# A change to a kernel

A Trainium2 kernel in Tile for eight cores. Each change is traced through the code before it is run; then its result is given, and at the end why.

## The reference

~~~python
import jax, jax.numpy as jnp
from jax import lax
import numpy as np
D_MODEL = 1024
BATCH = 1
SEQ = 1024
DEPTH = 1
CHUNK = 64
RET_HEADS = 4
RET_QK_DIM = 256
RET_V_DIM = 256
RET_QK = RET_HEADS * RET_QK_DIM
RET_V = RET_HEADS * RET_V_DIM
POOL_WINDOWS = (2, 4, 8, 16)
POOL_GROUPS = 4
POOL_GROUP_DIM = 256
POOL_WIDTH = POOL_GROUPS * POOL_GROUP_DIM
N_BRANCH = 2
IN_WIDTH = 2 * RET_QK + 2 * RET_V + POOL_WIDTH + N_BRANCH * D_MODEL
D_FF = 2816
ROPE_BASE = 10000.0
NORM_EPS = 1e-6
FFN_RES_WEIGHT = 0.5
kernel_name = "hybrid_retention_pool_macaron"
def rmsnorm(x, g):
    xf = x.astype(jnp.float32)
    y = xf * lax.rsqrt(jnp.mean(xf * xf, axis=-1, keepdims=True) + NORM_EPS)
    return (y * g.astype(jnp.float32)).astype(x.dtype)
def swiglu_ffn(x, w_in, w_out):
    gate, up = jnp.split(x @ w_in, 2, axis=-1)
    return (jax.nn.silu(gate) * up) @ w_out
def rotary(x):
    s, d = x.shape[1], x.shape[-1]
    half = d // 2
    inv_freq = ROPE_BASE ** (-jnp.arange(half, dtype=jnp.float32) / half)
    ang = jnp.arange(s, dtype=jnp.float32)[:, None] * inv_freq[None, :]
    cos = jnp.cos(ang)[None, :, None, :].astype(x.dtype)
    sin = jnp.sin(ang)[None, :, None, :].astype(x.dtype)
    x1, x2 = x[..., :half], x[..., half:]
    return jnp.concatenate([x1 * cos - x2 * sin, x1 * sin + x2 * cos], axis=-1)
def retention(q, k, v):
    b, s, h, dk = q.shape
    dv = v.shape[-1]
    nc = s // CHUNK
    log_gamma = jnp.log(1.0 - 2.0 ** (-5.0 - jnp.arange(h, dtype=jnp.float32)))
    idx = jnp.arange(CHUNK, dtype=jnp.float32)
    inner_decay = jnp.exp(log_gamma[:, None, None] * jnp.abs(idx[:, None] - idx[None, :]))
    q_decay = jnp.exp(log_gamma[None, :] * (idx[:, None] + 1.0))
    k_decay = jnp.exp(log_gamma[None, :] * (CHUNK - 1.0 - idx[:, None]))
    chunk_decay = jnp.exp(log_gamma * CHUNK)
    qc = q.reshape(b, nc, CHUNK, h, dk)
    kc = k.reshape(b, nc, CHUNK, h, dk)
    vc = v.reshape(b, nc, CHUNK, h, dv)
    scores = jnp.einsum("bnchd,bnshd->bnhcs", qc, kc) * inner_decay[None, None]
    inner = jnp.einsum("bnhcs,bnshe->bnche", scores, vc)
    def step(state, inp):
        q_i, k_i, v_i = inp
        cross = jnp.einsum("bchd,bhde->bche", q_i * q_decay[None, :, :, None], state)
        new_state = state * chunk_decay[None, :, None, None] + jnp.einsum(
            "bchd,bche->bhde", k_i * k_decay[None, :, :, None], v_i)
        return new_state, cross
    state0 = jnp.zeros((b, h, dk, dv), jnp.float32)
    xs = (qc.transpose(1, 0, 2, 3, 4), kc.transpose(1, 0, 2, 3, 4), vc.transpose(1, 0, 2, 3, 4))
    _, cross = lax.scan(step, state0, xs)
    out = inner + cross.transpose(1, 0, 2, 3, 4)
    return out.reshape(b, s, h, dv)
def multiscale_pool(p, w_group, scale):
    b, s, _ = p.shape
    pf = p.astype(jnp.float32).reshape(b, s, POOL_GROUPS, POOL_GROUP_DIM)
    cs = jnp.concatenate([jnp.zeros((b, 1, POOL_GROUPS, POOL_GROUP_DIM), jnp.float32),
                          jnp.cumsum(pf, axis=1)], axis=1)
    t = jnp.arange(s, dtype=jnp.float32)
    outs = []
    for g, w in enumerate(POOL_WINDOWS):
        cs_g = cs[:, :, g]
        shifted = jnp.pad(cs_g[:, : s + 1 - w], ((0, 0), (w - 1, 0), (0, 0)))
        count = jnp.minimum(t + 1.0, float(w))[None, :, None]
        outs.append((cs_g[:, 1:] - shifted) / count - pf[:, :, g])
    pooled = jnp.stack(outs, axis=2)
    mixed = jnp.einsum("bsgc,gcd->bsgd", pooled, w_group.astype(jnp.float32))
    return (mixed.reshape(b, s, POOL_WIDTH) * scale.astype(jnp.float32)).astype(p.dtype)
def setup_float32(seed: int = 0) -> dict:
    key = jax.random.key(0)
    ks = jax.random.split(key, 20)
    f32 = jnp.float32
    def nrm(k, shape, fan_in):
        return jax.random.normal(k, shape, f32) * (fan_in ** -0.5)
    def gain(k, shape):
        return 1.0 + 0.02 * jax.random.normal(k, shape, f32)
    return {
        "x": jax.random.normal(ks[0], (BATCH, SEQ, D_MODEL), f32),
        "norm_ffn1": gain(ks[1], (DEPTH, D_MODEL)),
        "ffn1_w_in": nrm(ks[2], (DEPTH, D_MODEL, 2 * D_FF), D_MODEL),
        "ffn1_w_out": nrm(ks[3], (DEPTH, D_FF, D_MODEL), D_FF),
        "norm_mix": gain(ks[4], (DEPTH, D_MODEL)),
        "w_in": nrm(ks[5], (DEPTH, D_MODEL, IN_WIDTH), D_MODEL),
        "gate_bias": 0.02 * jax.random.normal(ks[6], (DEPTH, N_BRANCH, D_MODEL), f32),
        "pool_w": nrm(ks[7], (DEPTH, POOL_GROUPS, POOL_GROUP_DIM, POOL_GROUP_DIM), POOL_GROUP_DIM),
        "pool_scale": gain(ks[8], (DEPTH, POOL_WIDTH)),
        "w_ret_up": nrm(ks[9], (DEPTH, RET_V, D_MODEL), RET_V),
        "w_pool_up": nrm(ks[10], (DEPTH, POOL_WIDTH, D_MODEL), POOL_WIDTH),
        "w_out": nrm(ks[11], (DEPTH, D_MODEL, D_MODEL), D_MODEL),
        "norm_ffn2": gain(ks[12], (DEPTH, D_MODEL)),
        "ffn2_w_in": nrm(ks[13], (DEPTH, D_MODEL, 2 * D_FF), D_MODEL),
        "ffn2_w_out": nrm(ks[14], (DEPTH, D_FF, D_MODEL), D_FF),
        "norm_final": gain(ks[15], (D_MODEL,)),
    }
def reference_float32(x, norm_ffn1, ffn1_w_in, ffn1_w_out, norm_mix, w_in, gate_bias, pool_w,
              pool_scale, w_ret_up, w_pool_up, w_out, norm_ffn2, ffn2_w_in, ffn2_w_out,
              norm_final):
    b, s, _ = x.shape
    split_points = [RET_QK, 2 * RET_QK, 2 * RET_QK + RET_V, 2 * RET_QK + 2 * RET_V,
                    2 * RET_QK + 2 * RET_V + POOL_WIDTH]
    h = x
    for l in range(DEPTH):
        h = h + FFN_RES_WEIGHT * swiglu_ffn(rmsnorm(h, norm_ffn1[l]), ffn1_w_in[l], ffn1_w_out[l])
        u = rmsnorm(h, norm_mix[l])
        proj = u @ w_in[l]
        q, k, v, g_ret, p, gates = jnp.split(proj, split_points, axis=-1)
        q = rotary(q.reshape(b, s, RET_HEADS, RET_QK_DIM))
        k = rotary(k.reshape(b, s, RET_HEADS, RET_QK_DIM)) * (RET_QK_DIM ** -0.5)
        v = v.reshape(b, s, RET_HEADS, RET_V_DIM)
        ret = retention(q.astype(jnp.float32), k.astype(jnp.float32), v.astype(jnp.float32))
        ret = ret * lax.rsqrt(jnp.mean(ret * ret, axis=-1, keepdims=True) + NORM_EPS)
        ret = ret.reshape(b, s, RET_V).astype(proj.dtype) * jax.nn.silu(g_ret)
        pool_out = multiscale_pool(p, pool_w[l], pool_scale[l])
        gate = jax.nn.sigmoid(gates.reshape(b, s, N_BRANCH, D_MODEL) + gate_bias[l])
        merged = gate[:, :, 0] * (ret @ w_ret_up[l]) + gate[:, :, 1] * (pool_out @ w_pool_up[l])
        h = h + merged @ w_out[l]
        h = h + FFN_RES_WEIGHT * swiglu_ffn(rmsnorm(h, norm_ffn2[l]), ffn2_w_in[l], ffn2_w_out[l])
    return rmsnorm(h, norm_final)
_drawn_inputs = setup_float32
def setup_float32(seed=0):
    import zlib
    import numpy as np
    out = dict(_drawn_inputs(seed))
    spreads = {}
    factors = {'norm_ffn1': 5.562,
     'norm_mix': 3.919,
     'gate_bias': 8.0,
     'pool_scale': 20.9,
     'norm_ffn2': 21.38,
     'norm_final': 8.187}
    for name, (base, spread) in spreads.items():
        noise = np.random.default_rng([zlib.crc32(name.encode()), seed]).standard_normal(out[name].shape)
        drawn = base * np.exp(spread * noise) if base else spread * noise
        out[name] = __import__('jax').numpy.asarray(drawn.astype(out[name].dtype))
    for name, factor in factors.items():
        out[name] = (out[name] * factor).astype(out[name].dtype)
    return out
def setup_inputs():
    return {k: jnp.asarray(v).astype(jnp.bfloat16) for k, v in setup_float32(0).items()}
def reference(**inputs):
    out = reference_float32(**{k: v.astype(jnp.float32) for k, v in inputs.items()})
    return jax.tree.map(lambda v: v.astype(jnp.bfloat16), out)
~~~

## The kernel

This version passes the check below. Parts that the changes do not touch are left out, as marked.

~~~python
import math
import ml_dtypes
import numpy as np
from concourse import bass, mybir
from concourse.libnrt import PhysicalAddress, logical_to_physical_core_id
from concourse.replica_groups import get_dma_mask_from_physical
BF = mybir.dt.bfloat16
F32 = mybir.dt.float32
ACT = mybir.ActivationFunctionType
ALU = mybir.AluOpType
ENG = mybir.EngineType
D = 1024
T = 256
P = 128
FF = 2816
FH = FF // 2
NJ = FH // P
KD = D // P
EPS = 1e-6
# ... lines 20 to 33 left out
def _tables():
# ... lines 35 to 41 left out
    for r in range(8):
# ... lines 43 to 65 left out
        for g in range(2):
            win = (2, 4, 8, 16)[2 * w + g]
            def band(j_pos, i_pos):
                ig = 256 * t + i_pos
                cnt = np.minimum(ig + 1.0, float(win))
                v = np.where((j_pos <= i_pos) & (j_pos > i_pos - win), 1.0 / cnt, 0.0)
# ... lines 72 to 78 left out
def kernel(tc, ins, outs):
# ... lines 80 to 86 left out
    ident_d = nc.inline_tensor(np.eye(P).astype(ml_dtypes.bfloat16), name="c_ident")
    V, S, PE, G = nc.vector, nc.scalar, nc.tensor, nc.gpsimd
    with (
        tc.tile_pool(name="wts", bufs=1) as wp,
        tc.tile_pool(name="cst", bufs=1) as cp,
        tc.tile_pool(name="per", bufs=1) as pp,
        tc.tile_pool(name="wrk", bufs=2) as kp,
        tc.tile_pool(name="ps", bufs=1, space=bass.MemoryType.PSUM) as psp,
        tc.tile_pool(name="dr", bufs=1, space=bass.MemoryType.DRAM) as dp,
        tc.manual_schedule(engines={ENG.PE, ENG.SP, ENG.Activation, ENG.DVE, ENG.Pool}),
    ):
        def acc():
            return psp.tile([P, 512], F32, name="acc", tag="acc", bufs=6)
        def trp():
            return psp.tile([P, 8, P], BF, name="trp", tag="trp", bufs=2)
        rx = {}
        for nm, shape in (
            ("f1_0", [P, D]), ("f1_1", [P, D]),
            ("st0", [P, D]), ("st1", [P, D]), ("st2", [P, D]),
            ("ph", [P, 512]),
            ("pl", [P, 4, T]), ("rt", [P, 4, T]),
# ... lines 108 to 114 stand in the diff
        pid_sp = nc.sync.partition_id()
        wsp = nc.sync.snap(pid_sp % 2)
# ... lines 117 to 122 stand in the diff
        vrow = lambda nm, pat, **k: ins[nm][:].rearrange(pat, **k)
        G.dma_start(out=vec0[:], in_=vrow("norm_ffn1", "o (c p) -> (o c) p", p=P))
        G.dma_start(out=vec[8:16], in_=vrow("norm_mix", "o (c p) -> (o c) p", p=P))
        G.dma_start(out=vec[16:24], in_=vrow("norm_ffn2", "o (c p) -> (o c) p", p=P))
        G.dma_start(out=vec[24:32], in_=vrow("gate_bias", "o b (c p) -> (o b c) p", p=P))
        G.dma_start(out=vec[32:36], in_=vrow("pool_scale", "o (c p) -> (o c) p", p=P))
        marker = cp.tile([1, 2], F32, name="marker")
        def mark():
            return G.memset(marker[:], 0.0)
        def after(load, trigger):
            tc.add_manual_dep(
                load.ins, trigger.ins.name,
                mybir.DependencyInfo(mybir.DependencyClass.Sync, mybir.DependencyReason.DATA),
                reason="the exchange goes first",
            )
        w1g = {}
        w2t = []
        def load_w1(name, gi, tag, halves=(0, 1)):
            src = ins[name][0].rearrange("(c p) f -> p c f", p=P)
            js = W1_GROUPS[gi]
            n = len(js) * P
            if halves[0] == 0:
                w1g[gi] = wp.tile([P, 2, KD, n], BF, name=f"w1_{gi}", tag=tag)
            t = w1g[gi]
            dmas = []
            for half in halves:
                off = wsp * FH + (half * FF + js[0] * P)
                dmas.append(nc.sync.dma_start(out=t[:, half], in_=src[:, :, bass.ds(off, n)]))
            return dmas[0]
        def load_ffn_out(name, parts=((0, 0, 6), (1, 0, 5))):
            src = ins[name][0].rearrange("(c p) d -> p c d", p=P)
            dmas = []
# ... lines 155 to 161 stand in the diff
        def load_sec(nm, sec, tag):
            t = wp.tile([P, KD, 512], BF, name="ws_" + nm, tag=tag)
            dma = nc.sync.dma_start(
                out=t[:].unsqueeze(2), in_=wis[:, :, bass.ds(wsp + sec, 1), :]
            )
            wsec[nm] = t
            return dma
        wup = {}
        def load_up(nm, key, tag):
            t = wp.tile([P, 2, 4, 512], BF, name="wu_" + nm, tag=tag)
            src = ins[key][0].rearrange("(h c p) e -> p h c e", h=2, p=P)
            dma = nc.sync.dma_start(out=t[:, 0:1], in_=src[:, bass.ds(wsp, 1)])
            nc.sync.dma_start(out=t[:, 1:2], in_=src[:, bass.ds(wsp * (-1) + 1, 1)])
            wup[nm] = t
            return dma
        for gi in range(5):
            load_w1("ffn1_w_in", gi, f"A{gi}")
        w2s = ins["ffn1_w_out"][0].rearrange("(c p) d -> p c d", p=P)
        for gi in range(2):
            w2t.append(wp.tile([P, (6, 5)[gi], D], BF, name=f"w2_{gi}", tag=f"w2_{gi}"))
        for n in range(2):
            for gi, (a, b) in enumerate(((0, 6), (6, 11))):
                cs = slice(n * 512, (n + 1) * 512)
                nc.sync.dma_start(out=w2t[gi][:, :, cs], in_=w2s[:, a:b, cs])
        load_sec("v", 4, "Bv")
        tabs = cp.tile([P, 2, 2, 2, T], BF, name="tabs")
        masks = cp.tile([P, 2, 384], BF, name="masks")
        pb = cp.tile([P, 2, 400], BF, name="pb")
        coef = cp.tile([P, 8], F32, name="coef")
        def load_tables(pairs):
            for dst, src in pairs:
                letters = " ".join("abcdefg"[: len(dst.shape)])
                nc.sync.dma_start(
                    out=dst[:],
                    in_=src[bass.ds(pid_sp, 1)].rearrange(f"o {letters} -> (o a) {letters[2:]}"),
                )
        gfin = cp.tile([P, D], BF, name="gfin")
        ones = cp.tile([P, P], BF, name="ones")
        V.memset(ones[:], 1.0)
        negh = cp.tile([P, 4], F32, name="negh")
        V.memset(negh[:], -0.5)
        inv256 = cp.tile([P, 1], BF, name="inv256")
# ... lines 204 to 210 stand in the diff
            replica_groups=GROUPS,
            shared_outs=[t[:] for t in rx.values()],
            sems=NSEM,
        ) as cc:
            sems = list(cc.sems)
            nxt = [0]
            def route(arm, dst_logical):
                ph = logical_to_physical_core_id(dst_logical, arm.node_id_4)
                pa = PhysicalAddress.from_phys(ph)
                return pa, get_dma_mask_from_physical(arm.pa.phys, ph)
            def take_sem():
                nxt[0] += 1
                return sems[nxt[0] - 1]
            def pair_send(dst, src):
                sem = take_sem()
                for arm in tc.SwitchCoreId([ENG.Pool], n=128):
                    pa, mask = route(arm, arm.logical ^ 1)
                    cc.remote_dma(
                        dst, src, remote_sem=sem, pid=pa.pnc, routing_id=pa.rid,
                        dma_engine_mask=mask,
                    )
                cc.wait_inc(sem, 16, acquire=[dst], expected_ns=0)
            gT = cp.tile([P, 40], F32, name="gT")
            hbias = cp.tile([P, 8], F32, name="hbias")
            def new_ss():
                return kp.tile([P, 4], F32, name="ss", tag="ss", bufs=4)
            def square(h, n, ss):
                junk = kp.tile([P, 512], BF, name="junk", tag="b16", bufs=4)
                S.activation(
                    junk[:], h[:, n * 512:(n + 1) * 512], ACT.Square,
                    scale=1.0 / 32.0, accum_out=ss[:, n:n + 1],
                )
            def square_v(src, init, dst):
                junk = kp.tile([P, 512], BF, name="junk", tag="b16", bufs=4)
                n = src.shape[1]
                V.tensor_tensor_reduce(
                    junk[:, 0:n], src, src, 1.0 / 1024.0, init, ALU.mult, ALU.add, dst
                )
            def inv_pow(ss):
                G.tensor_tensor(ss[:, 3:4], ss[:, 2:3], negh[:, 0:1], ALU.pow)
            def scale(h, ss):
                un = kp.tile([P, D], BF, name="un", tag="un", bufs=1)
                V.tensor_scalar(un[:, 0:512], h[:, 0:512], ss[:, 3:4], None, ALU.mult)
                S.activation(un[:, 512:1024], h[:, 512:1024], ACT.Copy, scale=ss[:, 3:4])
                return un
            def norm_T(un, b, goff, uT, nact=3):
                bs = slice(b * P, (b + 1) * P)
                for q in range(2):
                    pt = trp()
                    for c in range(4):
                        PE.transpose(pt[:, c, :], un[:, (q * 4 + c) * P:(q * 4 + c + 1) * P], ident[:])
                    if q == 0:
                        V.tensor_tensor(
                            uT[:, 0:4, bs], pt[:, 0:4, :],
                            gT[:, goff:goff + 4].unsqueeze(2).to_broadcast([P, 4, P]), ALU.mult,
                        )
                    else:
                        for c in range(nact):
                            S.activation(uT[:, 4 + c, bs], pt[:, c, :], ACT.Copy,
                                         scale=gT[:, goff + 4 + c:goff + 5 + c])
                        for c in range(nact, 4):
                            V.tensor_scalar(uT[:, 4 + c, bs], pt[:, c, :], gT[:, goff + 4 + c:goff + 5 + c],
                                            None, ALU.mult)
            def ffn_half(ps, uT, j, half, t0, n):
                gi = next(i for i, g in enumerate(W1_GROUPS) if j in g)
                jo = (j - W1_GROUPS[gi][0]) * P
                for k in range(KD):
                    PE.matmul(
                        ps[:, half * 256:half * 256 + n],
                        lhsT=w1g[gi][:, half, k, jo:jo + P],
# ... lines 281 to 283 left out
            def ffn_act(ps, actT, j, t0, n):
                sg = kp.tile([P, 256], BF, name="sg", tag="sg", bufs=2)
                S.activation(sg[:, 0:n], ps[:, 0:n], ACT.Silu)
                V.tensor_tensor(actT[:, j, t0:t0 + n], sg[:, 0:n], ps[:, 256:256 + n], ALU.mult)
# ... lines 288 to 293 left out
            def out_mm(lhs, rhs, nk, b, n, ps=None, ks=None):
                bs = slice(b * P, (b + 1) * P)
                ns = slice(n * 512, (n + 1) * 512)
                ps = ps or acc()
                for k in ks or range(nk):
                    PE.matmul(ps[:], lhsT=lhs[:, k, bs], rhs=rhs(k, ns), start=k == 0, stop=k == nk - 1)
                return ps
            def out_evac(ps, n, b, res, hl, sb, whole=False):
                ns = slice(n * 512, (n + 1) * 512)
                copy = S.copy(sb[:, ns], ps[:])
                V.scalar_tensor_tensor(hl[:, ns], ps[:], 0.5, res[:, ns], ALU.mult, ALU.add)
                if not whole:
                    pair_send(rx[f"f1_{b}"][:, ns], sb[:, ns])
                elif n == 1:
                    pair_send(rx[f"f1_{b}"][:], sb[:])
                return copy
            def combine_a(hl, b, ss):
                for n in range(2):
                    ns = slice(n * 512, (n + 1) * 512)
                    V.scalar_tensor_tensor(hl[:, ns], rx[f"f1_{b}"][:, ns], 0.5, hl[:, ns], ALU.mult, ALU.add)
                    square(hl, n, ss)
            def combine(hl, b, n, ss):
                ns = slice(n * 512, (n + 1) * 512)
                V.scalar_tensor_tensor(hl[:, ns], rx[f"f1_{b}"][:, ns], 0.5, hl[:, ns], ALU.mult, ALU.add)
                if n == 0:
                    square(hl, 0, ss)
                else:
                    V.tensor_scalar(ss[:, 1:2], ss[:, 0:1], EPS, None, ALU.add)
                    square_v(hl[:, ns], ss[:, 1:2], ss[:, 2:3])
                    inv_pow(ss)
            def sendbuf():
                return kp.tile([P, D], BF, name="sb", tag="sb", bufs=2)
            w2k = lambda k, ns: w2t[0][:, k, ns] if k < 6 else w2t[1][:, k - 6, ns]
            wps = acc()
            def warm_up(n):
                for i in range(n):
                    PE.matmul(wps[:], lhsT=warm[:, 0:P], rhs=warm[:], start=True, stop=True)
            warm_up(6)
            xss = [new_ss(), new_ss()]
            uT1 = pp.tile([P, KD, T], BF, name="uT1", tag="uT", bufs=2)
            vt = trp()
            PE.transpose(vt[:, 0, 0:8], vec0[:], ident[0:8, 0:8])
            warm_up(2)
            for b in range(2):
                square(xin[:, b], 0, xss[b])
                square_v(xin[:, b, 512:1024], EPS, xss[b][:, 1:2])
                if b == 0:
                    V.tensor_tensor(xss[b][:, 2:3], xss[b][:, 0:1], xss[b][:, 1:2], ALU.add)
# ... lines 342 to 349 stand in the diff
                pts = []
# ... lines 351 to 357 stand in the diff
                        uT1[:, c:c + n, bs], pt[:, i:i + n, :],
                        gT[:, c:c + n].unsqueeze(2).to_broadcast([P, n, P]), ALU.mult,
                    )
                evac(pts[0], 0, 0, 1)
                evac(pts[0], 1, 1, 2)
                for i in range(3):
                    S.activation(uT1[:, 3 + i, bs], pts[1][:, i, :], ACT.Copy, scale=gT[:, 3 + i:4 + i])
                evac(pts[2], 0, 6, 2)
            dg = diag_x(0)
            V.tensor_tensor(xss[1][:, 2:3], xss[1][:, 0:1], xss[1][:, 1:2], ALU.add)
            inv_pow(xss[1])
            norm_x(0, dg)
            dg = diag_x(1)
            warm_up(1)
            actT = pp.tile([P, NJ, T], BF, name="actT1", tag="actT", bufs=1)
            pss = [acc(), acc()]
            ffn_half(pss[0], uT1, 0, 0, 0, P)
            norm_x(1, dg)
            ffn_half(pss[1], uT1, 1, 0, 0, P)
            for j in range(2):
# ... lines 378 to 382 left out
            PE.transpose(vt[:, 0, 0:36], vec[0:36, :], ident[0:36, 0:36])
            V.tensor_copy(gT[:, 8:36], vt[:, 0, 8:36])
            V.tensor_scalar(hbias[:], vt[:, 0, 24:32], 0.5, None, ALU.mult)
            ffn_in(uT1, actT, range(7, 11), 0, P)
            h1 = [pp.tile([P, D], F32, name=f"h1_{b}", tag=f"h{b}", bufs=1) for b in range(2)]
            uT2 = pp.tile([P, KD, T], BF, name="uT2", tag="uT", bufs=2)
            qT = pp.tile([P, 4, T], BF, name="qT")
            kT = pp.tile([P, 4, T], BF, name="kT", tag="ta")
            vtok = [pp.tile([P, 512], BF, name=f"vtok{b}") for b in range(2)]
            ptok = [pp.tile([P, 512], BF, name=f"ptok{b}") for b in range(2)]
            sb = sendbuf()
            out_evac(out_mm(actT, w2k, NJ, 0, 0), 0, 0, xin[:, 0], h1[0], sb)
            ffn_in(uT1, actT, range(7, 9), P, P)
            out_evac(out_mm(actT, w2k, NJ, 0, 1), 1, 0, xin[:, 0], h1[0], sb)
            after(load_sec("p", 8, "Bp"), mark())
            load_sec("k", 2, "Bk")
            load_tables(((tabs, tabs_d),))
            ss = new_ss()
            combine(h1[0], 0, 0, ss)
            ffn_in(uT1, actT, range(9, 11), P, P)
            combine(h1[0], 0, 1, ss)
            un = scale(h1[0], ss)
            sb = sendbuf()
            out_evac(out_mm(actT, w2k, NJ, 1, 0), 0, 1, xin[:, 1], h1[1], sb)
            ps = out_mm(actT, w2k, NJ, 1, 1, ks=range(0, 5))
            norm_T(un, 0, 8, uT2)
            out_evac(out_mm(actT, w2k, NJ, 1, 1, ps=ps, ks=range(5, NJ)), 1, 1, xin[:, 1], h1[1], sb)
            after(load_sec("q", 0, "Bq"), mark())
            load_tables(((pb, pb_d), (masks, masks_d), (coef, coef_d)))
            load_sec("g", 6, "Bg")
            poolw = pp.tile([P, 4, T], BF, name="poolw", tag="xth")
            nc.sync.dma_start(
                out=poolw[:], in_=ins["pool_w"][0].rearrange("g (c p) e -> p (g c) e", p=P)
            )
            load_sec("a", 10, "A0")
            def rope_mm(nm, b, ps=None, cs=range(4)):
                bs = slice(b * P, (b + 1) * P)
                ps = ps or acc()
                for c in cs:
                    for k in range(KD):
                        PE.matmul(
# ... lines 424 to 427 left out
            def rope(ps, which, dst, b):
                bs = slice(b * P, (b + 1) * P)
                pv = ps[:].rearrange("p (h f t) -> p h f t", h=2, f=2)
                A = kp.tile([P, 2, 2, P], F32, name="ropeA", tag="f32t", bufs=3)
                B = kp.tile([P, 2, 2, P], F32, name="ropeB", tag="f32t", bufs=3)
                cb = tabs[:, which, 0, :, bs].unsqueeze(2).to_broadcast([P, 2, 2, P])
                sbn = tabs[:, which, 1, :, bs].unsqueeze(2).to_broadcast([P, 2, 2, P])
                V.tensor_tensor(A[:], pv, cb, ALU.mult)
                V.tensor_tensor(B[:], pv, sbn, ALU.mult)
                dv = dst[:, :, bs].rearrange("p (h f) t -> p h f t", f=2)
                V.tensor_tensor(dv[:, :, 0], A[:, :, 0], B[:, :, 1], ALU.subtract)
                V.tensor_tensor(dv[:, :, 1], A[:, :, 1], B[:, :, 0], ALU.add)
            def tok_mm(nm, b, ps=None, ks=range(KD)):
                bs = slice(b * P, (b + 1) * P)
# ... lines 442 to 446 left out
            def k_tok(b):
                pt = trp()
# ... lines 449 to 458 left out
            un = scale(h1[1], ss)
# ... lines 460 to 467 left out
            st_sem, ph_sem = take_sem(), take_sem()
            S.copy(ptok[1][:], tok_mm("p", 1)[:])
            for arm in tc.SwitchCoreId([ENG.Pool], n=128):
                base, r = arm.logical - arm.logical % 8, arm.logical % 8
                pa, mask = route(arm, base + (r + 2) % 8)
                cc.remote_dma(
                    rx["ph"][:], ptok[1][:], remote_sem=ph_sem, pid=pa.pnc,
                    routing_id=pa.rid, dma_engine_mask=mask,
# ... lines 476 to 488 left out
            for arm in tc.SwitchCoreId([ENG.Pool], n=128):
                base, r = arm.logical - arm.logical % 8, arm.logical % 8
                cnt = 0
                for d in range(3):
                    pa, mask = route(arm, base + (r + 2 * (d + 1)) % 8)
                    cc.remote_dma(
                        rx[f"st{d}"][:], stv, remote_sem=st_sem, pid=pa.pnc,
                        routing_id=pa.rid, dma_engine_mask=mask,
# ... lines 497 to 501 left out
            cc.wait_inc(st_sem, cnt, acquire=[rx[f"st{d}"][:] for d in range(3)], expected_ns=0)
# ... lines 503 to 505 left out
            for arm in tc.SwitchCoreId([ENG.Pool], n=128):
                base, r = arm.logical - arm.logical % 8, arm.logical % 8
                src_ph = logical_to_physical_core_id(base + (r - 2) % 8, arm.node_id_4)
                cnt = bin(get_dma_mask_from_physical(src_ph, arm.pa.phys)).count("1")
                cc.wait_inc(ph_sem, cnt, acquire=[rx["ph"][:]])
# ... lines 511 to 540 left out
            for g in range(2):
                ps = acc()
                for c in range(2):
                    cs = slice(g * 256 + c * P, g * 256 + (c + 1) * P)
# ... lines 545 to 603 left out
            for h in range(2):
# ... lines 605 to 616 left out
                V.tensor_tensor(
                    rg[:], ps[:].rearrange("p (a b) -> p a b", a=2), sgT[:, h * 2:h * 2 + 2, :], ALU.mult
                )
                sqs.append(sq)
                rgs.append(rg)
            gates((0, 1), 0)
            p2 = trp()[:].rearrange("p a b -> p (a b)").bitcast(F32)
            for h in range(2):
                for b in range(2):
                    for e in range(2):
                        PE.matmul(p2[:, h * 2 + b:h * 2 + b + 1], lhsT=sqs[h][:, e * T + b * P:e * T + (b + 1) * P],
                                  rhs=inv256[:], start=e == 0, stop=e == 1)
            rss = kp.tile([P, 8], F32, name="rss")
            V.tensor_scalar(rss[:, 0:4], p2[:, 0:4], EPS, None, ALU.add)
            G.tensor_tensor(rss[:, 4:8], rss[:, 0:4], negh[:], ALU.pow)
            diag = kp.tile([P, 4, P], BF, name="diag", tag="b16", bufs=4)
            for c in range(4):
                V.tensor_scalar(diag[:, c, :], ident[:], rss[:, 4 + c:5 + c], None, ALU.mult)
# ... lines 635 to 637 left out
            PE.matmul(rb[:], lhsT=ones[:], rhs=diag[:].rearrange("p a b -> p (a b)"), start=True, stop=True)
            for h in range(2):
                V.tensor_tensor(
                    retT[:, h * 2:h * 2 + 2, :], rgs[h][:],
                    rb[:, h * T:(h + 1) * T].unsqueeze(1).to_broadcast([P, 2, T]), ALU.mult,
                )
            pair_send(rx["rt"][:], retT[:])
            mT = pp.tile([P, 4, T], BF, name="mT", tag="ta")
            h2 = h1
            def up(ps, ci, c2, b, br, nm, loc, ks):
                bs = slice(b * P, (b + 1) * P)
                c = c2 * 2 + ci
                o = ci * 256 + br * P
                for k in ks:
                    src = loc if k < 4 else rx[nm]
                    PE.matmul(
                        ps[:, o:o + P], lhsT=wup[nm][:, k // 4, k % 4, c * P:(c + 1) * P],
                        rhs=src[:, k % 4, bs], start=k == 0, stop=k == 7,
# ... lines 656 to 658 left out
            def merge(ps, c2, b):
                bs = slice(b * P, (b + 1) * P)
                mt = kp.tile([P, 2, 2, P], BF, name="mt", tag="b16", bufs=4)
                V.scalar_tensor_tensor(
                    mt[:], th[:, c2 * 2:c2 * 2 + 2, :, bs], 1.0,
                    ps[:].rearrange("p (a b t) -> p a b t", a=2, b=2), ALU.add, ALU.mult,
                )
                V.tensor_tensor(mT[:, c2 * 2:c2 * 2 + 2, bs], mt[:, :, 0], mt[:, :, 1], ALU.add)
            w1g.clear()
            w1_tags = ["Bk", "Bv", "Bp", "Bq", "Bg"]
            after(load_w1("ffn2_w_in", 0, w1_tags[0]), mark())
# ... lines 670 to 680 left out
            for c2 in range(2):
                rt_part(0, c2, 0, range(4, 8))
                rt_part(0, c2, 1, range(8))
                merge(ups[0, c2], c2, 0)
            gates((2,), 1)
            wok = lambda k, ns: wo[:, k, ns]
            sb = sendbuf()
            for n in range(2):
                out_evac(out_mm(mT, wok, 4, 0, n), n, 0, h1[0], h2[0], sb, True)
            after(load_w1("ffn2_w_in", 2, w1_tags[2]), mark())
            load_w1("ffn2_w_in", 3, w1_tags[3])
            load_w1("ffn2_w_in", 4, w1_tags[4], (0,))
            load_ffn_out("ffn2_w_out", ((1, 4, 5),))
            pl_part(1)
            ss = new_ss()
            combine_a(h2[0], 0, ss)
            gates((3,), 1)
            for c2 in range(2):
                for ci in range(2):
                    rt_part(1, c2, ci, range(8))
                merge(ups[1, c2], c2, 1)
# ... lines 702 to 708 stand in the diff
            sb = sendbuf()
            for n in range(2):
                out_mm(mT, wok, 4, 1, n, ps=pss[n], ks=(2, 3))
# ... lines 712 to 718 stand in the diff
            for n in range(2):
                combine(h2[1], 1, n, ss)
            ffn_in(uT3, actT2, range(2, 4), 0, P)
# ... lines 722 to 760 stand in the diff
                sq(h3[b][:, cs])
                V.tensor_tensor(hg[:, c0 % 512:c0 % 512 + n], h3[b][:, cs], gfin[:, cs], ALU.mult)
            def sq_act(dst):
                def f(src):
                    n = src.shape[1]
# ... lines 766 to 780 stand in the diff
            for n in range(2):
# ... lines 782 to 821 stand in the diff
~~~

## The check

Each version is built for the chip and then run in the instruction-level simulator with its race detector on. The run must end, and the outputs must be finite and agree with the reference within bounds. A version can fail by a data race, a semaphore race, a deadlock, NaN or inf, wrong values, a read of memory that it has not written, or a refusal by the build. The simulator fills memory that was never written with NaN and refuses most reads of bytes that still belong to an earlier tile. Tile gives a tile its slot at its first write; tiles of one tag take their slots in the order in which the code first writes them, while other ready work may be reordered; a deadlock over slots is found when the kernel is built.

## Change 1, to the kernel above

~~~diff
--- before.py
+++ after.py
@@ -108,7 +108,8 @@
         ):
             rx[nm] = pp.tile(shape, BF, name="rx_" + nm)
         rx["fin0"] = dp.tile([3, P, 2, 512], BF, name="rx_fin0")
-        rx["fin1"] = pp.tile([P, 2, 3, 2, 256], BF, name="rx_fin1")
+        rx["near"] = pp.tile([P, 3, 258], F32, name="rx_near")
+        rx["far"] = pp.tile([P, 4, 258], F32, name="rx_far")
         xin = pp.tile([P, 2, D], BF, name="xin", tag="xth")
         xsrc = ins["x"][0].rearrange("(b p) d -> p b d", p=P)
         nc.sync.dma_start(out=xin[:, 0], in_=xsrc[:, 0])
@@ -117,6 +118,8 @@
         ident = cp.tile([P, P], BF, name="ident")
         S.dma_start(out=xin[:, 1], in_=xsrc[:, 1])
         S.dma_start(out=ident[:], in_=ident_d[:])
+        pid_v = V.partition_id()
+        wv = V.snap(pid_v % 2)
         vec0 = cp.tile([8, P], BF, name="vec0")
         vec = cp.tile([40, P], BF, name="vec")
         V.memset(vec[0:8], 0.0)
@@ -155,7 +158,11 @@
             for gi, a, b in parts:
                 if a == 0:
                     w2t[gi:gi + 1] = [wp.tile([P, (6, 5)[gi], D], BF, name=f"w2_{gi}", tag=f"w2_{gi}")]
-                dmas.append(nc.sync.dma_start(out=w2t[gi][:, a:b], in_=src[:, gi * 6 + a:gi * 6 + b]))
+                for n, off in enumerate((wsp * (-512) + 512, wsp * 512)):
+                    dmas.append(nc.sync.dma_start(
+                        out=w2t[gi][:, a:b, n * 512:(n + 1) * 512],
+                        in_=src[:, gi * 6 + a:gi * 6 + b, bass.ds(off, 512)],
+                    ))
             return dmas[0]
         wsec = {}
         wis = ins["w_in"][0].rearrange("(c p) (s e) -> p c s e", p=P, e=512)
@@ -204,7 +211,8 @@
         warm = cp.tile([P, 512], BF, name="warm")
         V.memset(warm[:], 0.0)
         V.memset(inv256[:], 1.0 / 256.0)
-        V.memset(rx["fin1"][:], 0.0)
+        V.memset(rx["near"][:], 0.0)
+        V.memset(rx["far"][:], 0.0)
         S.activation(cp.tile([1, 1], BF, name="tabl")[:], warm[0:1, 0:1], ACT.Silu)
         NSEM = 20
         with tc.collective(
@@ -342,8 +350,8 @@
                     inv_pow(xss[b])
                     V.tensor_copy(gT[:, 0:8], vt[:, 0, 0:8])
             def diag_x(b):
-                dg = kp.tile([P, P], BF, name="dg", tag="dg", bufs=2)
-                V.tensor_scalar(dg[:], ident[:], xss[b][:, 3:4], None, ALU.mult)
+                dg = kp.tile([P, 512], BF, name="dg", tag="b16", bufs=4)[:, 0:P]
+                V.tensor_scalar(dg, ident[:], xss[b][:, 3:4], None, ALU.mult)
                 return dg
             def norm_x(b, dg):
                 bs = slice(b * P, (b + 1) * P)
@@ -351,7 +359,7 @@
                 for cs in ((0, 1, 2), (3, 4, 5), (6, 7)):
                     pt = acc()[:].rearrange("p (a b) -> p a b", a=4)
                     for i, c in enumerate(cs):
-                        PE.matmul(pt[:, i, :], lhsT=xin[:, b, c * P:(c + 1) * P], rhs=dg[:], start=True, stop=True)
+                        PE.matmul(pt[:, i, :], lhsT=xin[:, b, c * P:(c + 1) * P], rhs=dg, start=True, stop=True)
                     pts.append(pt)
                 def evac(pt, i, c, n):
                     V.tensor_tensor(
@@ -702,7 +710,7 @@
                 if c2 == 0:
                     V.scalar_tensor_tensor(ss[:, 2:3], ss[:, 0:1], EPS, ss[:, 1:2], ALU.add, ALU.add)
                     inv_pow(ss)
-                    un = scale(h2[0], ss)
+            un = scale(h2[0], ss)
             pss = [out_mm(mT, wok, 4, 1, n, ks=(0, 1)) for n in range(2)]
             uT3 = pp.tile([P, KD, T], BF, name="uT3", tag="uT", bufs=2)
             norm_T(un, 0, 16, uT3)
@@ -712,7 +720,11 @@
                 out_evac(pss[n], n, 1, h1[1], h2[1], sb, True)
             after(load_w1("ffn2_w_in", 4, w1_tags[4], (1,)), mark())
             load_ffn_out("ffn2_w_out", ((0, 0, 6),))
-            nc.sync.dma_start(out=gfin[:], in_=ins["norm_final"][:].partition_broadcast(P))
+            for n, off in enumerate((wsp * (-512) + 512, wsp * 512)):
+                nc.sync.dma_start(
+                    out=gfin[:, n * 512:(n + 1) * 512],
+                    in_=ins["norm_final"][bass.ds(off, 512)].partition_broadcast(P),
+                )
             actT2 = pp.tile([P, NJ, T], BF, name="actT2", tag="actT", bufs=1)
             ffn_in(uT3, actT2, range(0, 2), 0, P)
             ss = new_ss()
@@ -722,39 +734,32 @@
             un = scale(h2[1], ss)
             ffn_in(uT3, actT2, range(4, 7), 0, P)
             norm_T(un, 1, 16, uT3)
+            h3 = [pp.tile([P, D], F32, name="h3_0", tag="xth"), pp.tile([P, 512], F32, name="h3_1", tag="ta")]
+            V.tensor_copy(h3[0][:, 0:512], h2[0][:, bass.ds(wv * (-512) + 512, 512)])
+            V.tensor_copy(h3[0][:, 512:1024], h2[0][:, bass.ds(wv * 512, 512)])
+            V.tensor_copy(h3[1][:], h2[1][:, bass.ds(wv * 512, 512)])
             ffn_in(uT3, actT2, range(7, NJ), 0, P)
-            h3 = h1
-            fin = [pp.tile([P, 2, 512], BF, name=f"fin{b}", tag=f"tb{b}") for b in range(2)]
+            fin = pp.tile([P, 2, 512], BF, name="fin", tag="tb0")
             ov = out[0].rearrange("(t b p) d -> b p t d", p=P, b=2)
             ob = out[0].rearrange("(t b p) d -> b t p d", p=P, b=2)
-            def fin_send(b, parts, local=None):
-                fsems = [take_sem() for p in parts]
+            def fin_send(src, dst, acq):
+                sem = take_sem()
                 for arm in tc.SwitchCoreId([ENG.Pool], n=128):
                     base, r = arm.logical - arm.logical % 8, arm.logical % 8
-                    for sem, (src, dst, acq) in zip(fsems, parts):
-                        if r >= 2:
-                            pa, mask = route(arm, base)
-                            cc.remote_dma(
-                                dst((r >> 1) - 1, r & 1), src(r & 1), remote_sem=sem, pid=pa.pnc,
-                                routing_id=pa.rid, dma_engine_mask=mask, local_sem=local,
-                            )
-                        elif r == 0:
-                            cnt = 0
-                            for c in range(2, 8):
-                                sp = logical_to_physical_core_id(base + c, arm.node_id_4)
-                                cnt += bin(get_dma_mask_from_physical(sp, arm.pa.phys)).count("1")
-                            cc.wait_inc(sem, cnt, acquire=[acq])
-                if local is not None:
-                    m = mark()
-                    for arm in tc.SwitchCoreId([ENG.Pool], n=128):
-                        base, r = arm.logical - arm.logical % 8, arm.logical % 8
-                        if r >= 2:
-                            pa, mask = route(arm, base)
-                            cc.wait_inc(
-                                local, len(parts) * bin(mask).count("1"), acquire_for_writing=[fin[b][:]],
-                                block_collective=True,
-                            )
-                    return m
+                    if r >= 2:
+                        pa, mask = route(arm, base)
+                        cc.remote_dma(
+                            dst((r >> 1) - 1, r & 1), src, remote_sem=sem, pid=pa.pnc,
+                            routing_id=pa.rid, dma_engine_mask=mask,
+                        )
+                    elif r == 0:
+                        cc.wait_inc(sem, arrivals(arm, base, range(2, 8)), acquire=[acq])
+            def arrivals(arm, base, senders):
+                n = 0
+                for c in senders:
+                    sp = logical_to_physical_core_id(base + c, arm.node_id_4)
+                    n += bin(get_dma_mask_from_physical(sp, arm.pa.phys)).count("1")
+                return n
             def final_piece(b, c0, n, hg, sq):
                 cs = slice(c0, c0 + n)
                 V.scalar_tensor_tensor(h3[b][:, cs], rx[f"f1_{b}"][:, cs], 0.5, h3[b][:, cs], ALU.mult, ALU.add)
@@ -766,15 +771,20 @@
                     junk = kp.tile([P, 512], BF, name="junk", tag="b16", bufs=4)
                     S.activation(junk[:, 0:n], src, ACT.Square, scale=1.0 / 32.0, accum_out=dst)
                 return f
-            def final_out(b, c0, n, sb):
-                cs = slice(c0, c0 + n)
+            def final_mm(b, c0, n):
                 ps = acc()
                 for k in range(NJ):
-                    PE.matmul(ps[:, 0:n], lhsT=actT2[:, k, b * P:(b + 1) * P], rhs=w2k(k, cs),
+                    PE.matmul(ps[:, 0:n], lhsT=actT2[:, k, b * P:(b + 1) * P], rhs=w2k(k, slice(c0, c0 + n)),
                               start=k == 0, stop=k == NJ - 1)
+                return ps
+            def final_out(b, c0, n, sb, keep=True):
+                cs = slice(c0, c0 + n)
+                ps = final_mm(b, c0, n)
                 S.copy(sb[:, cs], ps[:, 0:n])
-                V.scalar_tensor_tensor(h3[b][:, cs], ps[:, 0:n], 0.5, h2[b][:, cs], ALU.mult, ALU.add)
-                pair_send(rx[f"f1_{b}"][:, cs], sb[:, cs])
+                if keep:
+                    V.scalar_tensor_tensor(h3[b][:, cs], ps[:, 0:n], 0.5, h3[b][:, cs], ALU.mult, ALU.add)
+                c1 = (c0 + 512) % 1024
+                pair_send(rx[f"f1_{b}"][:, c1:c1 + n], sb[:, cs])
             def new_hg():
                 return [kp.tile([P, 512], F32, name="hg", tag="f32t", bufs=3) for n in range(2)]
             sb = sendbuf()
@@ -782,40 +792,87 @@
                 final_out(0, n * 512, 512, sb)
             ffn_in(uT3, actT2, range(0, 4), P, P)
             ss, hg = new_ss(), new_hg()
-            final_piece(0, 0, 512, hg[0], lambda h: square_v(h, EPS, ss[:, 0:1]))
-            final_piece(0, 512, 512, hg[1], lambda h: square_v(h, ss[:, 0:1], ss[:, 2:3]))
+            final_piece(0, 512, 512, hg[1], lambda h: square_v(h, EPS, ss[:, 0:1]))
+            final_piece(0, 0, 512, hg[0], lambda h: square_v(h, ss[:, 0:1], ss[:, 2:3]))
             inv_pow(ss)
-            V.tensor_scalar(fin[0][:, 0], hg[0][:], ss[:, 3:4], None, ALU.mult)
-            S.activation(fin[0][:, 1], hg[1][:], ACT.Copy, scale=ss[:, 3:4])
-            fin_send(0, [(lambda w: fin[0][:, w, :], lambda t, w: rx["fin0"][t, :, w, :], rx["fin0"][:])])
+            V.tensor_scalar(fin[:, 0], hg[0][:], ss[:, 3:4], None, ALU.mult)
+            S.activation(fin[:, 1], hg[1][:], ACT.Copy, scale=ss[:, 3:4])
+            fin_send(fin[:, 1, :], lambda t, w: rx["fin0"][t, :, w, :], rx["fin0"][:])
             ffn_in(uT3, actT2, range(4, NJ), P, P)
+            finu = pp.tile([P, 258], F32, name="finu", tag="tb1")
+            fss = finu[:, 256:258]
+            fbf = finu[:, 0:256].bitcast(BF)
+            near, far, read = take_sem(), take_sem(), take_sem()
+            def own_send(lo, hi, last):
+                for arm in tc.SwitchCoreId([ENG.Pool], n=128):
+                    base, r = arm.logical - arm.logical % 8, arm.logical % 8
+                    if r >= 1:
+                        pa, mask = route(arm, base)
+                        dst = rx["near"][:, r - 1, lo:hi] if r < 4 else rx["far"][:, r - 4, lo:hi]
+                        cc.remote_dma(
+                            dst, finu[:, lo:hi], remote_sem=near if r < 4 else far, pid=pa.pnc,
+                            routing_id=pa.rid, dma_engine_mask=mask, local_sem=read,
+                        )
+                    elif last:
+                        cc.wait_inc(near, 2 * arrivals(arm, base, range(1, 4)), acquire=[rx["near"][:]])
             sb = sendbuf()
-            ss, hg = new_ss(), new_hg()
-            final_out(1, 0, 512, sb)
-            final_out(1, 512, 256, sb)
-            st0 = nc.sync.dma_start(out=ov[0, :, 0], in_=fin[0][:].rearrange("p a c -> p (a c)"))
-            V.scalar_tensor_tensor(h3[1][:, 0:512], rx["f1_1"][:, 0:512], 0.5, h3[1][:, 0:512], ALU.mult, ALU.add)
-            V.tensor_tensor(hg[0][:], h3[1][:, 0:512], gfin[:, 0:512], ALU.mult)
-            final_out(1, 768, 256, sb)
-            after(st0, mark())
-            sq_act(ss[:, 0:1])(h3[1][:, 0:512])
+            final_out(1, 0, 512, sb, keep=False)
+            after(nc.sync.dma_start(out=ov[0, :, 0, 0:512], in_=fin[:, 1]), mark())
+            nc.sync.dma_start(out=ov[0, :, 0, 512:1024], in_=fin[:, 0])
             with tc.If(pid_sp < 1):
                 nc.sync.dma_start(out=ob[0, 1:4], in_=rx["fin0"][:].rearrange("t p a c -> t p (a c)"))
-            final_piece(1, 512, 256, hg[1], sq_act(ss[:, 1:2]))
-            V.scalar_tensor_tensor(ss[:, 0:1], ss[:, 0:1], EPS, ss[:, 1:2], ALU.add, ALU.add)
-            final_piece(1, 768, 256, hg[1], lambda h: square_v(h, ss[:, 0:1], ss[:, 2:3]))
-            inv_pow(ss)
-            parts = []
-            for q in range(2):
-                qs = slice(q * 256, (q + 1) * 256)
-                V.tensor_scalar(fin[1][:, 0, qs], hg[0][:, qs], ss[:, 3:4], None, ALU.mult)
-                S.activation(fin[1][:, 1, qs], hg[1][:, qs], ACT.Copy, scale=ss[:, 3:4])
-                parts.append((
-                    lambda w, qs=qs: fin[1][:, w, qs], lambda t, w, q=q: rx["fin1"][:, q, t, w, :], rx["fin1"][:, q],
-                ))
-            sent = fin_send(1, parts, take_sem())
-            after(nc.sync.dma_start(out=ov[1, :, 0], in_=fin[1][:].rearrange("p a c -> p (a c)")), sent)
-            oq = out[0].rearrange("(t b p) (w q c) -> b q p t w c", p=P, b=2, w=2, q=2)
-            for q in range(2):
-                for w in range(2):
-                    nc.sync.dma_start(out=oq[1, q, :, 1:4, w], in_=rx["fin1"][:, q, :, w])
+            h3o = h3[1]
+            rxo = rx["f1_1"]
+            psa = final_mm(1, 512, 256)
+            V.scalar_tensor_tensor(h3o[:, 0:256], psa[:, 0:256], 0.5, h3o[:, 0:256], ALU.mult, ALU.add)
+            psb = final_mm(1, 768, 256)
+            V.scalar_tensor_tensor(h3o[:, 0:256], rxo[:, 512:768], 0.5, h3o[:, 0:256], ALU.mult, ALU.add)
+            sq_act(fss[:, 0:1])(h3o[:, 0:256])
+            V.scalar_tensor_tensor(h3o[:, 256:512], rxo[:, 768:1024], 0.5, h3o[:, 256:512], ALU.mult, ALU.add)
+            V.tensor_tensor(fbf[:, 0:256], h3o[:, 0:256], gfin[:, 512:768], ALU.mult)
+            own_send(0, 128, False)
+            V.scalar_tensor_tensor(h3o[:, 256:512], psb[:, 0:256], 0.5, h3o[:, 256:512], ALU.mult, ALU.add)
+            sq_act(fss[:, 1:2])(h3o[:, 256:512])
+            V.tensor_tensor(fbf[:, 256:512], h3o[:, 256:512], gfin[:, 768:1024], ALU.mult)
+            own_send(128, 258, True)
+            sx = kp.tile([P, 16], F32, name="sx")
+            ot = wp.tile([P, 4, D], BF, name="ot", tag="A0")
+            def total(i):
+                V.scalar_tensor_tensor(
+                    sx[:, 8 + i:10 + i], sx[:, 2 * i:2 * i + 4].rearrange("p (t w) -> p t w", w=2)[:, :, 0], EPS,
+                    sx[:, 2 * i:2 * i + 4].rearrange("p (t w) -> p t w", w=2)[:, :, 1], ALU.add, ALU.add,
+                )
+                G.tensor_tensor(sx[:, 12 + i:14 + i], sx[:, 8 + i:10 + i], negh[:, 0:2], ALU.pow)
+            def norm_out(t, w, src, eng):
+                dst = ot[:, t, w * 512:(w + 1) * 512]
+                if eng is V:
+                    V.tensor_scalar(dst, src, sx[:, 12 + t:13 + t], None, ALU.mult)
+                else:
+                    S.activation(dst, src, ACT.Copy, scale=sx[:, 12 + t:13 + t])
+            V.tensor_tensor(sx[:, 0:1], fss[:, 0:1], fss[:, 1:2], ALU.add)
+            n32 = rx["near"]
+            V.tensor_tensor(sx[:, 1:4], n32[:, :, 256], n32[:, :, 257], ALU.add)
+            total(0)
+            for arm in tc.SwitchCoreId([ENG.Pool], n=128):
+                base, r = arm.logical - arm.logical % 8, arm.logical % 8
+                if r == 0:
+                    cc.wait_inc(far, 2 * arrivals(arm, base, range(4, 8)), acquire=[rx["far"][:]])
+                else:
+                    pa, mask = route(arm, base)
+                    cc.wait_inc(
+                        read, 2 * bin(mask).count("1"), acquire_for_writing=[finu[:]], block_collective=True,
+                    )
+            f32 = rx["far"]
+            norm_out(0, 0, fbf, V)
+            nc.sync.dma_start(out=ov[1, :, 0, 0:512], in_=ot[:, 0, 0:512])
+            norm_out(0, 1, rx["near"][:, 0, 0:256].bitcast(BF), V)
+            nc.sync.dma_start(out=ov[1, :, 0, 512:1024], in_=ot[:, 0, 512:1024])
+            norm_out(1, 1, rx["near"][:, 2, 0:256].bitcast(BF), S)
+            norm_out(1, 0, rx["near"][:, 1, 0:256].bitcast(BF), V)
+            nc.sync.dma_start(out=ov[1, :, 1], in_=ot[:, 1])
+            V.tensor_tensor(sx[:, 4:8], f32[:, :, 256], f32[:, :, 257], ALU.add)
+            total(2)
+            for t in (2, 3):
+                norm_out(t, 1, rx["far"][:, 2 * t - 3, 0:256].bitcast(BF), (V, S)[t - 2])
+                norm_out(t, 0, rx["far"][:, 2 * t - 4, 0:256].bitcast(BF), V)
+                nc.sync.dma_start(out=ov[1, :, t], in_=ot[:, t])
~~~

### Trace

**Step 1, hunks in order.**
- `rx["fin1"]` (6144 B per partition) becomes `near` [P,3,258] F32 (3096 B) and `far` [P,4,258] F32 (4128 B).
- The Vector queue gains `pid_v` and `wv`.
- `load_ffn_out` issues two column-half loads per part, at register offsets.
- `near` and `far` are memset.
- `dg` moves from tag `dg` to tag `b16`.
- `un = scale(h2[0], ss)` leaves the c2 loop.
- `gfin` is loaded in two swapped halves.
- `h3` gets tiles of its own, in tags `xth` and `ta`.
- `fin` becomes one tile in `tb0`; `fin_send` and `final_out` are rewritten.
- The tail for b=1 is new: `finu` (`tb1`), `own_send`, `sx`, `ot` (`A0`), semaphores `near`, `far`, `read`.

**Step 2, column permutation.** Offsets are `(wsp * (-512) + 512, wsp * 512)`. For w=0, local columns 0:512 hold global 512:1024, and local 512:1024 hold global 0:512. For w=1, they are global 0:512 and 512:1024. Local second half is therefore a core's own half. Weights, `gfin` and the `h3[0]` copies use the same pair, and `h3[1]` takes `wv * 512`. The largest end is 512+512=1024, in bounds. Does the exchange follow it? The sender's local 0:512 is the peer's own half. `c1 = (c0 + 512) % 1024` gives 512, the peer's local own half; c0=512 gives 0. Both agree.

**Step 3, do the ffn1 weights get permuted by mistake?** They are loaded by the separate `w2s` loop with fixed `cs`, so h1 and h2 stay in global order. The copies into `h3` then permute them once.

**Step 4, `dg` in `b16`, four slots.** First writes in code order are four junk tiles (two per b), then dg0, then dg1. dg0 takes the slot of a junk whose square has ended, and dg1 that of another. Neither earlier tile waits for a dg, so no cycle forms. dg0 is [P,P], as the matmul needs.

**Step 5, new tile slots.** `h3_0` is 4096 B, as `xin` is in `xth`. `h3_1` is 2048 B, equal to `mT` in `ta`; `mT` is last read by `out_mm(... ks=(2, 3))`, issued before the copies. `ot` is 8192 B, equal to `ws_a` in `A0`. Hidden lines may hold other users of these tags, but the printed order puts the new first writes at the end. Net space growth is near 1080 − 512 + 64 B; the total cannot be formed.

**Step 6, can the peer overwrite `rx["f1_0"]` before `combine_a` has read it?** The halves are now swapped. The peer's final send follows its `combine(h2[1])`, which needs the whole `f1_1` send from this core. That send needs Scalar copies queued after both `square` calls of `combine_a`, and each square needs the Vector read of its half. Both halves are thus read whichever arrives first.

For `f1_1`, the peer's Pool waits for this core's `final_out(0, ...)` sends before its b=1 sends. Those sends need `actT2` rows 7 to 10, made by Vector operations queued after `combine(h2[1])`. The old values have been read.

**Step 7, `final_out(1, 0, 512, sb, keep=False)`.** It sends to `rx["f1_1"][:, 512:1024]` and waits for 16 with that region acquired. Later reads are `rxo[:, 512:768]` and `rxo[:, 768:1024]`, both inside it. Half 0:512 is no longer sent or read. `h3o` receives h2 + 0.5·psa (or psb) + 0.5·rx for 256 columns each; addition order differs but every term appears once.

**Step 8, b=0 output.** `fin[:, 1]` is the core's own half and goes to `rx["fin0"][t, :, w, :]`. Core 0 has w=0, so `ov[0, :, 0, 0:512]` from `fin[:, 1]` and 512:1024 from `fin[:, 0]` are right. Cores 2 to 7 fill t 0..2, and core 0 awaits all six.

**Step 9, semaphores.** `near` on core 0 gets two sends from each of cores 1, 2, 3 and is waited once for `2 * arrivals(..., range(1, 4))`, the full total. `far` gets two from each of 4..7, waited once for that total. On r≥1, `read` gets two local completions and is waited once for `2 * bin(mask).count("1")`. Could an intermediate value satisfy one? The Trainium skill's DMA page warns against sharing a semaphore between transfers in flight, but its case is a partial count; each wait here equals every increment that exists. Printed calls plus one pool exchange make 17 semaphores, below `NSEM = 20`, and fewer than before; unseen calls cannot be counted.

**Step 10, is `finu` sent whole?** `own_send(0, 128)` carries 128 F32, or `fbf` 0:256, written just before. `own_send(128, 258)` carries `fbf` 256:512 and both sums; `fss` 0 and 1 are written earlier on Scalar. Vector's write of `fbf[:, 256:512]` starts at F32 column 128, disjoint from the first send's source. Nothing writes `finu` after the second send.

**Step 11, tail indices.** r−1 maps `near` 0,1,2 to (t0,w1), (t1,w0), (t1,w1). `sx` 0..3 are r=0..3. `total(0)` writes `sx` 8:10 and 12:14; `total(2)` reads 4:8 and writes 10:12 and 14:16. For t=2, `2 * t - 3` is 1 (r=5, w1) and `2 * t - 4` is 0 (r=4, w0); t=3 gives 3 and 2. All match. The 1/32 scale squared gives 1/1024, and EPS is added once.

**Step 12, unwritten bytes.** On cores 1..7 nobody sends, but the memsets give zeros; pow sees EPS and stays finite. On core 0 every column of each slot 0:258 arrives before the read. `sx` columns are each written before use. `ot[:, 0]` is stored half by half, each after its write, and `ot[:, t]` for t=1, 2, 3 only after both halves.

**Step 13, engines and hangs.** pow on GpSimd reads SBUF only, and PSUM is read by Vector and Scalar. Operands are 4-byte aligned. Pool order on core 0 is both own-send arms, near wait, pow, far wait. Near needs only remote Pools, which send without waiting on core 0's tail. The far wait stands after `total(0)`, whose inputs need near only. No cycle appears. psa and psb come from `acc`, six whole banks, so PE writing psb does not meet Vector reading psa.

**Step 14, removed waits.** The old local wait guarded `fin[1]`; `fin[1]` no longer exists and `read` guards `finu`. b=0 had no local wait, and `fin`'s slot is not reused.

**Step 15, forecast.** No printed line yields a fault. The riskiest access is Vector's register-offset read of h2 together with the swapped exchange; `c1 = (c0 + 512) % 1024` and the matching acquire close it. The remaining doubt is the per-arm acquires and unseen space. A pass is expected.

Verdict before the run: it passes the check (chance of passing: 77 in 100).

### Result

The version passed the check.

## Why change 1 passed

A near version produced NaN or inf:

~~~text
concourse.bass_interp.WorkerFailure: Worker process crashed during simulation: 8 (exit code 1)
Worker 8 raised bass_rust.NonfiniteError: finu_4067 has 4 nan elements, 0.01201923076923077%
~~~

From that version to this one (the hunks that bear on the fault; 2 others are left out):

~~~diff
--- before.py
+++ after.py
@@ -109,6 +109,6 @@
             rx[nm] = pp.tile(shape, BF, name="rx_" + nm)
         rx["fin0"] = dp.tile([3, P, 2, 512], BF, name="rx_fin0")
-        rx["near"] = pp.tile([P, 3, 516], BF, name="rx_near")
-        rx["far"] = pp.tile([P, 4, 516], BF, name="rx_far")
+        rx["near"] = pp.tile([P, 3, 258], F32, name="rx_near")
+        rx["far"] = pp.tile([P, 4, 258], F32, name="rx_far")
         xin = pp.tile([P, 2, D], BF, name="xin", tag="xth")
         xsrc = ins["x"][0].rearrange("(b p) d -> p b d", p=P)
@@ -800,6 +800,7 @@
             fin_send(fin[:, 1, :], lambda t, w: rx["fin0"][t, :, w, :], rx["fin0"][:])
             ffn_in(uT3, actT2, range(4, NJ), P, P)
-            finu = pp.tile([P, 516], BF, name="finu", tag="tb1")
-            fss = finu[:, 512:516].bitcast(F32)
+            finu = pp.tile([P, 258], F32, name="finu", tag="tb1")
+            fss = finu[:, 256:258]
+            fbf = finu[:, 0:256].bitcast(BF)
             near, far, read = take_sem(), take_sem(), take_sem()
             def own_send(lo, hi, last):
@@ -829,14 +830,12 @@
             sq_act(fss[:, 0:1])(h3o[:, 0:256])
             V.scalar_tensor_tensor(h3o[:, 256:512], rxo[:, 768:1024], 0.5, h3o[:, 256:512], ALU.mult, ALU.add)
-            V.tensor_tensor(finu[:, 0:256], h3o[:, 0:256], gfin[:, 512:768], ALU.mult)
-            own_send(0, 256, False)
+            V.tensor_tensor(fbf[:, 0:256], h3o[:, 0:256], gfin[:, 512:768], ALU.mult)
+            own_send(0, 128, False)
             V.scalar_tensor_tensor(h3o[:, 256:512], psb[:, 0:256], 0.5, h3o[:, 256:512], ALU.mult, ALU.add)
             sq_act(fss[:, 1:2])(h3o[:, 256:512])
-            V.tensor_tensor(finu[:, 256:512], h3o[:, 256:512], gfin[:, 768:1024], ALU.mult)
-            own_send(256, 516, True)
+            V.tensor_tensor(fbf[:, 256:512], h3o[:, 256:512], gfin[:, 768:1024], ALU.mult)
+            own_send(128, 258, True)
             sx = kp.tile([P, 16], F32, name="sx")
             ot = wp.tile([P, 4, D], BF, name="ot", tag="A0")
-            def f32v(t, n):
-                return t[:].rearrange("p a b -> p (a b)").bitcast(F32).rearrange("p (a b) -> p a b", a=n)
             def total(i):
                 V.scalar_tensor_tensor(
~~~

The weakest place is `finu`, which carries bf16 outputs and two fp32 sums in one send. In the near version it was a BF tile, `finu = pp.tile([P, 516], BF, ...)`, with the sums written through `finu[:, 512:516].bitcast(F32)`.

The message counts 4 NaN elements as 0.01201923076923077%, which makes 33280 elements, or 128 × 260: the slice of `own_send(256, 516, True)` read as BF. The message names only the tile, but no other access of `finu` printed there spans 260 columns, so the send is the reader. Each fp32 sum is there read as two bf16 values. Its low half holds arbitrary mantissa bits, and when the eight bits at bf16's exponent place are all ones that half reads as NaN or inf although the sum is finite.

The deciding rule, from the message and the code, is that the finite check judges bytes by the dtype of the accessed operand. Now `finu = pp.tile([P, 258], F32, ...)` keeps the sums as F32. The outputs, written through `fbf`, form F32 words whose exponent comes from the upper bf16, so finite outputs give finite words. `near` and `far` are F32 too, so both ends of the send agree. With equal dtypes at both ends the DMA does no cast, so on the chip the send should leave these bytes as they are; that is not run.

The trace in hindsight. The forecast was right, but no step asked which dtype the mixed payload is read as; step 10 checked only that `finu` is written before each send and not overwritten after it. Step 5's 64 B for `sx` is too low: `sx` names no `bufs`, and its pool `wrk` has `bufs=2`, so it takes two slots, 128 B. Step 6's "the peer's Pool waits" does not hold through `cc.wait_inc`: a plain `cc.wait_inc` executes nothing. The peer's Vector read of `rx["f1_0"]` in `final_piece` waits, and its queue order delays the later `actT2` rows. Step 13's "near wait, pow, far wait" on Pool is false for the same reason: only the `block_collective=True` wait runs on Pool, on cores 1 to 7. Step 9's 17 semaphores rests on one unseen pool exchange. The pass settles the doubts over space and per-arm acquires in the simulator.

To carry over. When one remote send mixes bf16 data with fp32 statistics, check the dtype in which the send reads each byte: fp32 sums read as bf16 can show NaN in the simulator, while finite bf16 pairs read as F32 stay finite.
